# Low-part weight split for the Pool-assigned halves, moved from a GpSimd subtract to a ScalarE negated copy plus an accumulating DMA

A Trainium2 kernel in raw Bass, reviewed for correctness before it was run.

## The reference

~~~python
import math
import jax, jax.numpy as jnp
from jax import lax
import numpy as np
D_MODEL = 1024
BATCH = 1
SEQ = 512
DEPTH = 1
CHUNK = 64
N_ATTN_HEADS = 8
HEAD_DIM = 64
ATTN_WIDTH = N_ATTN_HEADS * HEAD_DIM
CONV_GROUPS = 8
CONV_WIDTH_CH = 512
CONV_K = 3
Q_BLOCK = 128
FFN_HIDDEN = int(math.ceil(8 * D_MODEL / 3 / 256) * 256)
RMS_EPS = 1e-6
_COLS = [ATTN_WIDTH, ATTN_WIDTH, ATTN_WIDTH, N_ATTN_HEADS,
         CONV_WIDTH_CH, CONV_WIDTH_CH, CONV_WIDTH_CH,
         D_MODEL, D_MODEL]
IN_COLS = sum(_COLS)
_SPLITS = list(np.cumsum(_COLS)[:-1])
def rmsnorm(x, g):
    xf = x.astype(jnp.float32)
    y = xf * lax.rsqrt(jnp.mean(xf * xf, axis=-1, keepdims=True) + RMS_EPS)
    return (y * g.astype(jnp.float32)).astype(x.dtype)
def causal_depthwise_conv(z, w):
    c = z.shape[-1]
    return lax.conv_general_dilated(
        z, w[:, None, :].astype(z.dtype), window_strides=(1,),
        padding=[(CONV_K - 1, 0)], dimension_numbers=("NWC", "WIO", "NWC"),
        feature_group_count=c)
def forgetting_attention(q, k, v, logf):
    s_len = q.shape[1]
    scale = 1.0 / math.sqrt(q.shape[-1])
    c = jnp.cumsum(logf, axis=1).transpose(0, 2, 1)
    outs = []
    for s0 in range(0, s_len, Q_BLOCK):
        s1 = s0 + Q_BLOCK
        logits = jnp.einsum("bqhd,bkhd->bhqk", q[:, s0:s1], k[:, :s1],
                            preferred_element_type=jnp.float32) * scale
        logits = logits + c[:, :, s0:s1, None] - c[:, :, None, :s1]
        qpos = jnp.arange(s0, s1)[:, None]
        kpos = jnp.arange(s1)[None, :]
        logits = jnp.where(kpos <= qpos, logits, -jnp.inf)
        p = jax.nn.softmax(logits, axis=-1)
        outs.append(jnp.einsum("bhqk,bkhd->bqhd", p.astype(v.dtype), v[:, :s1]))
    return jnp.concatenate(outs, axis=1)
def mixer(h, w_in, b_f, conv_w, w_branch, w_out):
    bsz, s_len, _ = h.shape
    proj = jnp.einsum("bsd,dn->bsn", h, w_in)
    q, k, v, f_logit, g_b, g_c, hc, gate_conv, gate_attn = jnp.split(proj, _SPLITS, axis=-1)
    ya = g_b * causal_depthwise_conv(g_c * hc, conv_w)
    shp = (bsz, s_len, N_ATTN_HEADS, HEAD_DIM)
    logf = jax.nn.log_sigmoid(f_logit.astype(jnp.float32) + b_f.astype(jnp.float32))
    yb = forgetting_attention(q.reshape(shp), k.reshape(shp), v.reshape(shp), logf)
    yb = yb.reshape(bsz, s_len, ATTN_WIDTH)
    ya_d = jnp.einsum("bsc,cd->bsd", ya, w_branch[0])
    yb_d = jnp.einsum("bsc,cd->bsd", yb, w_branch[1])
    merged = jax.nn.sigmoid(gate_conv) * ya_d + jax.nn.sigmoid(gate_attn) * yb_d
    return jnp.einsum("bsd,de->bse", merged, w_out)
def swiglu(h, w_gate_up, w_down):
    gu = jnp.einsum("bsd,df->bsf", h, w_gate_up)
    g, u = jnp.split(gu, 2, axis=-1)
    return jnp.einsum("bsf,fd->bsd", jax.nn.silu(g) * u, w_down)
def first_inputs(seed: int = 0) -> dict:
    key = jax.random.key(seed)
    ks = jax.random.split(key, 12)
    f32 = jnp.float32
    def nrm(k, shape, fan_in):
        return jax.random.normal(k, shape, f32) * (fan_in ** -0.5)
    def gain(k):
        return 1.0 + 0.05 * jax.random.normal(k, (DEPTH, D_MODEL), f32)
    return {
        "x": jax.random.normal(ks[0], (BATCH, SEQ, D_MODEL), f32),
        "norm_mix_pre": gain(ks[1]),
        "norm_mix_post": gain(ks[2]),
        "w_in": nrm(ks[3], (DEPTH, D_MODEL, IN_COLS), D_MODEL),
        "b_f": 2.0 + 0.5 * jax.random.normal(ks[4], (DEPTH, N_ATTN_HEADS), f32),
        "conv_w": nrm(ks[5], (DEPTH, CONV_K, CONV_WIDTH_CH), CONV_K),
        "w_branch": nrm(ks[6], (DEPTH, 2, ATTN_WIDTH, D_MODEL), ATTN_WIDTH),
        "w_out": nrm(ks[7], (DEPTH, D_MODEL, D_MODEL), D_MODEL),
        "norm_ffn_pre": gain(ks[8]),
        "norm_ffn_post": gain(ks[9]),
        "w_gate_up": nrm(ks[10], (DEPTH, D_MODEL, 2 * FFN_HIDDEN), D_MODEL),
        "w_down": nrm(ks[11], (DEPTH, FFN_HIDDEN, D_MODEL), FFN_HIDDEN),
    }
def first_block(x, norm_mix_pre, norm_mix_post, w_in, b_f, conv_w, w_branch, w_out,
              norm_ffn_pre, norm_ffn_post, w_gate_up, w_down):
    for l in range(DEPTH):
        h = rmsnorm(x, norm_mix_pre[l])
        m = mixer(h, w_in[l], b_f[l], conv_w[l], w_branch[l], w_out[l])
        x = x + rmsnorm(m, norm_mix_post[l])
        h = rmsnorm(x, norm_ffn_pre[l])
        f = swiglu(h, w_gate_up[l], w_down[l])
        x = x + rmsnorm(f, norm_ffn_post[l])
    return x
N_MIXERS = 2
EXPAND = 2
BRANCH = EXPAND * D_MODEL
EPS = 1e-6
DA_HEAD = 64
DA_HEADS = BRANCH // (2 * DA_HEAD)
DA_VDIM = 2 * DA_HEAD
S5_GROUP = 16
S5_GROUPS = BRANCH // S5_GROUP
S5_STATE = 64
S5_CHUNK = 128
DT_MIN = 1e-3
DT_MAX = 1e-1
def rms_norm(x, g):
    xf = x.astype(jnp.float32)
    y = xf * lax.rsqrt(jnp.mean(xf * xf, axis=-1, keepdims=True) + EPS)
    return (y * g.astype(jnp.float32)).astype(x.dtype)
def alibi_slopes(n_heads):
    return jnp.asarray(2.0 ** (-8.0 * np.arange(1, n_heads + 1) / n_heads), dtype=jnp.float32)
def lambda_init(layer_idx):
    return 0.8 - 0.6 * math.exp(-0.3 * layer_idx)
def diff_attention_layer(x, norm_g, w_in, q_norm_g, k_norm_g, lam_q1, lam_k1,
                         lam_q2, lam_k2, head_norm_g, w_out, layer_idx):
    b, s, _ = x.shape
    h = rms_norm(x, norm_g)
    q, k, v, z = jnp.split(h @ w_in, 4, axis=-1)
    q = rms_norm(q.reshape(b, s, DA_HEADS, 2, DA_HEAD), q_norm_g) * (DA_HEAD ** -0.5)
    k = rms_norm(k.reshape(b, s, DA_HEADS, 2, DA_HEAD), k_norm_g)
    v = v.reshape(b, s, DA_HEADS, DA_VDIM)
    f32 = jnp.float32
    lam_0 = lambda_init(layer_idx)
    lam = (jnp.exp(jnp.sum(lam_q1.astype(f32) * lam_k1.astype(f32)))
           - jnp.exp(jnp.sum(lam_q2.astype(f32) * lam_k2.astype(f32))) + lam_0)
    slopes = alibi_slopes(DA_HEADS)
    outs = []
    for blk in range(s // Q_BLOCK):
        q0 = blk * Q_BLOCK
        kv_len = q0 + Q_BLOCK
        qb = q[:, q0:kv_len]
        kb = k[:, :kv_len]
        vb = v[:, :kv_len]
        scores = jnp.einsum('bqhmd,bkhmd->bhmqk', qb, kb,
                            preferred_element_type=f32)
        dist = (jnp.arange(q0, kv_len)[:, None] - jnp.arange(kv_len)[None, :]).astype(f32)
        bias = jnp.where(dist >= 0, -slopes[:, None, None] * dist, -jnp.inf)
        probs = jax.nn.softmax(scores + bias[None, :, None], axis=-1)
        weights = probs[:, :, 0] - lam * probs[:, :, 1]
        outs.append(jnp.einsum('bhqk,bkhe->bqhe', weights.astype(v.dtype), vb))
    o = jnp.concatenate(outs, axis=1)
    o = rms_norm(o, head_norm_g) * (1.0 - lam_0)
    o = o.reshape(b, s, BRANCH) * jax.nn.silu(z)
    return x + o @ w_out
def _ssm_combine(e1, e2):
    a1r, a1i, b1r, b1i = e1
    a2r, a2i, b2r, b2i = e2
    return (a2r * a1r - a2i * a1i,
            a2r * a1i + a2i * a1r,
            a2r * b1r - a2i * b1i + b2r,
            a2r * b1i + a2i * b1r + b2i)
def s5_layer(x, norm_g, w_in, lam_re, lam_im, log_dt, b_re, b_im, c_re, c_im,
             d_skip, w_glu, b_glu, w_out):
    b, s, _ = x.shape
    f32 = jnp.float32
    h = rms_norm(x, norm_g)
    u, z = jnp.split(h @ w_in, 2, axis=-1)
    dt = jnp.exp(log_dt.astype(f32))[:, None]
    lr, li = lam_re.astype(f32), lam_im.astype(f32)
    mag = jnp.exp(lr * dt)
    ab_re, ab_im = mag * jnp.cos(li * dt), mag * jnp.sin(li * dt)
    den = lr * lr + li * li
    nr, ni = ab_re - 1.0, ab_im
    g_re = (nr * lr + ni * li) / den
    g_im = (ni * lr - nr * li) / den
    br, bi = b_re.astype(f32), b_im.astype(f32)
    bb_re = g_re[..., None] * br - g_im[..., None] * bi
    bb_im = g_re[..., None] * bi + g_im[..., None] * br
    cr, ci = c_re.astype(f32), c_im.astype(f32)
    n_chunks = s // S5_CHUNK
    ug = u.astype(f32).reshape(b, n_chunks, S5_CHUNK, S5_GROUPS, S5_GROUP)
    ug = jnp.moveaxis(ug, 1, 0)
    a_shape = (b, S5_CHUNK, S5_GROUPS, S5_STATE)
    a_re = jnp.broadcast_to(ab_re, a_shape)
    a_im = jnp.broadcast_to(ab_im, a_shape)
    def chunk_step(carry, u_c):
        h_re, h_im = carry
        bu_re = jnp.einsum('blgc,gpc->blgp', u_c, bb_re)
        bu_im = jnp.einsum('blgc,gpc->blgp', u_c, bb_im)
        acc_re, acc_im, st_re, st_im = lax.associative_scan(
            _ssm_combine, (a_re, a_im, bu_re, bu_im), axis=1)
        st_re = acc_re * h_re[:, None] - acc_im * h_im[:, None] + st_re
        st_im = acc_re * h_im[:, None] + acc_im * h_re[:, None] + st_im
        y = (jnp.einsum('blgp,gcp->blgc', st_re, cr)
             - jnp.einsum('blgp,gcp->blgc', st_im, ci))
        return (st_re[:, -1], st_im[:, -1]), y
    h0 = jnp.zeros((b, S5_GROUPS, S5_STATE), f32)
    _, ys = lax.scan(chunk_step, (h0, h0), ug)
    y = jnp.moveaxis(ys, 0, 1).reshape(b, s, BRANCH)
    y = y + d_skip.astype(f32) * u.astype(f32)
    y = jax.nn.gelu(y)
    y = y * jax.nn.sigmoid(y @ w_glu.astype(f32) + b_glu.astype(f32))
    y = y.astype(x.dtype) * jax.nn.silu(z)
    return x + y @ w_out
def second_inputs(seed: int = 0) -> dict:
    key = jax.random.key(seed)
    ks = jax.random.split(key, 32)
    nrm = jax.random.normal
    f32 = jnp.float32
    D, E, G, P, C = D_MODEL, BRANCH, S5_GROUPS, S5_STATE, S5_GROUP
    inp = {}
    inp['x'] = nrm(ks[0], (BATCH, SEQ, D), f32)
    inp['l0_norm_g'] = 1.0 + 0.02 * nrm(ks[1], (D,), f32)
    inp['l0_w_in'] = nrm(ks[2], (D, 4 * E), f32) * D ** -0.5
    inp['l0_q_norm_g'] = 1.0 + 0.02 * nrm(ks[3], (DA_HEAD,), f32)
    inp['l0_k_norm_g'] = 1.0 + 0.02 * nrm(ks[4], (DA_HEAD,), f32)
    inp['l0_lam_q1'] = 0.1 * nrm(ks[5], (DA_HEAD,), f32)
    inp['l0_lam_k1'] = 0.1 * nrm(ks[6], (DA_HEAD,), f32)
    inp['l0_lam_q2'] = 0.1 * nrm(ks[7], (DA_HEAD,), f32)
    inp['l0_lam_k2'] = 0.1 * nrm(ks[8], (DA_HEAD,), f32)
    inp['l0_head_norm_g'] = 1.0 + 0.02 * nrm(ks[9], (DA_VDIM,), f32)
    inp['l0_w_out'] = nrm(ks[10], (E, D), f32) * E ** -0.5
    inp['l1_norm_g'] = 1.0 + 0.02 * nrm(ks[11], (D,), f32)
    inp['l1_w_in'] = nrm(ks[12], (D, 2 * E), f32) * D ** -0.5
    n = jnp.arange(P, dtype=f32)
    inp['l1_lam_re'] = -0.5 + 0.01 * nrm(ks[13], (G, P), f32)
    inp['l1_lam_im'] = jnp.pi * n[None, :] + 0.01 * nrm(ks[14], (G, P), f32)
    inp['l1_log_dt'] = jax.random.uniform(ks[15], (G,), f32, math.log(DT_MIN), math.log(DT_MAX))
    inp['l1_b_re'] = nrm(ks[16], (G, P, C), f32) * (2.0 * C) ** -0.5
    inp['l1_b_im'] = nrm(ks[17], (G, P, C), f32) * (2.0 * C) ** -0.5
    inp['l1_c_re'] = nrm(ks[18], (G, C, P), f32) * (2.0 * P) ** -0.5
    inp['l1_c_im'] = nrm(ks[19], (G, C, P), f32) * (2.0 * P) ** -0.5
    inp['l1_d'] = 1.0 + 0.1 * nrm(ks[20], (E,), f32)
    inp['l1_w_glu'] = nrm(ks[21], (E, E), f32) * E ** -0.5
    inp['l1_b_glu'] = 0.01 * nrm(ks[22], (E,), f32)
    inp['l1_w_out'] = nrm(ks[23], (E, D), f32) * E ** -0.5
    return inp
def second_block(x, l0_norm_g, l0_w_in, l0_q_norm_g, l0_k_norm_g, l0_lam_q1, l0_lam_k1,
              l0_lam_q2, l0_lam_k2, l0_head_norm_g, l0_w_out,
              l1_norm_g, l1_w_in, l1_lam_re, l1_lam_im, l1_log_dt, l1_b_re, l1_b_im,
              l1_c_re, l1_c_im, l1_d, l1_w_glu, l1_b_glu, l1_w_out):
    mixers = [
        lambda h: diff_attention_layer(h, l0_norm_g, l0_w_in, l0_q_norm_g, l0_k_norm_g,
                                       l0_lam_q1, l0_lam_k1, l0_lam_q2, l0_lam_k2,
                                       l0_head_norm_g, l0_w_out, 0),
        lambda h: s5_layer(h, l1_norm_g, l1_w_in, l1_lam_re, l1_lam_im, l1_log_dt,
                           l1_b_re, l1_b_im, l1_c_re, l1_c_im, l1_d, l1_w_glu,
                           l1_b_glu, l1_w_out),
    ]
    for i in range(DEPTH):
        x = mixers[i % N_MIXERS](x)
    return x
def setup_inputs(seed=0):
    out = dict(first_inputs(seed))
    for name, value in second_inputs(seed + 1).items():
        if name != "x":
            out[name + "_2"] = value
    return out
def reference(
    x, norm_mix_pre, norm_mix_post, w_in, b_f, conv_w, w_branch, w_out, norm_ffn_pre,
    norm_ffn_post, w_gate_up, w_down, l0_norm_g_2, l0_w_in_2, l0_q_norm_g_2, l0_k_norm_g_2,
    l0_lam_q1_2, l0_lam_k1_2, l0_lam_q2_2, l0_lam_k2_2, l0_head_norm_g_2, l0_w_out_2,
    l1_norm_g_2, l1_w_in_2, l1_lam_re_2, l1_lam_im_2, l1_log_dt_2, l1_b_re_2, l1_b_im_2,
    l1_c_re_2, l1_c_im_2, l1_d_2, l1_w_glu_2, l1_b_glu_2, l1_w_out_2,
):
    x = first_block(
        x, norm_mix_pre, norm_mix_post, w_in, b_f, conv_w, w_branch, w_out, norm_ffn_pre,
        norm_ffn_post, w_gate_up, w_down,
    )
    return second_block(
        x, l0_norm_g_2, l0_w_in_2, l0_q_norm_g_2, l0_k_norm_g_2, l0_lam_q1_2, l0_lam_k1_2,
        l0_lam_q2_2, l0_lam_k2_2, l0_head_norm_g_2, l0_w_out_2, l1_norm_g_2, l1_w_in_2,
        l1_lam_re_2, l1_lam_im_2, l1_log_dt_2, l1_b_re_2, l1_b_im_2, l1_c_re_2, l1_c_im_2,
        l1_d_2, l1_w_glu_2, l1_b_glu_2, l1_w_out_2,
    )
_drawn_inputs = setup_inputs
def setup_inputs(seed=0):
    import zlib
    import numpy as np
    out = dict(_drawn_inputs(seed))
    spreads = {}
    factors = {'l0_norm_g_2': 5.251,
     'l0_q_norm_g_2': 8.0,
     'l0_k_norm_g_2': 8.0,
     'l0_lam_q1_2': 8.0,
     'l0_lam_k1_2': 8.0,
     'l0_lam_q2_2': 38.344,
     'l0_lam_k2_2': 30.376,
     'l0_head_norm_g_2': 25.613}
    for name, (base, spread) in spreads.items():
        noise = np.random.default_rng([zlib.crc32(name.encode()), seed]).standard_normal(out[name].shape)
        drawn = base * np.exp(spread * noise) if base else spread * noise
        out[name] = __import__('jax').numpy.asarray(drawn.astype(out[name].dtype))
    for name, factor in factors.items():
        out[name] = (out[name] * factor).astype(out[name].dtype)
    return out
~~~

## The kernel before

This version passed the check below.

Parts that the change does not touch are left out, as marked.

~~~python
from contextlib import ExitStack
import concourse.bass as bass
from concourse import mybir
F32 = mybir.dt.float32
F32R = mybir.dt.float32r
ACT = mybir.ActivationFunctionType
ALU = mybir.AluOpType
AX_X = mybir.AxisListType.X
P = 128
S = 512
D = 1024
TB = S // P
KD = D // P
FF = 2816
KF = FF // P
E2 = 2048
EPS = 1e-6
MASKED = -1e37
H1 = 8
H2 = 16
LAM0 = 0.2
QSEG = [0, 128, 384, 768]
KSEG = [0, 512, 896, 1152]
CAUSAL = 1280
C_Q, C_K, C_V, C_F, C_GB, C_GC, C_HC, C_SC, C_SA = 0, 512, 1024, 1536, 1544, 2056, 2568, 3080, 4104
PJ, SB, TBK = [0, 1, 2, 3], [4, 5], [6, 7]
HI4 = SB + TBK
PROJECTIONS = {"v", "qk", "cv", "gt", "br", "wo", "bo", "gu", "gp", "dn", "pj", "w2"}
BLOCKS = ["B11", "T3", "B21", "T2", "T1", "T4", "B22"]
BANKS = [0, 1, 0, 2, 3, 4, 3]
SUMS = ["T3", "T2", "T1", "T4"]
RING = [2, 3, 6, 7, 0, 1, 4, 5]
LASTJ = 10
# ... lines 34 to 40 left out
class Half:
    def __init__(self, nk, nc, parts, special=None):
        self.nk, self.nc, self.parts, self.special = nk, nc, parts, special
        self.step = max(1, 512 // nc)
# ... lines 45 to 51 left out
def row_bc(ap, n):
    return ap.rearrange("(a d) -> a d", a=1).to_broadcast([P, n])
def kview(w, k0, nk, c0, ncols):
    return w.rearrange("(k p) n -> p k n", p=P)[:, k0:k0 + nk, c0:c0 + ncols]
def flat(t):
    return t.rearrange("p a b -> p (a b)")
class Weights:
    def __init__(self, A, ot_v):
# ... lines 60 to 119 left out
        for n, h in enumerate(self.h):
            count[n % 3] += 16 * len(h.parts)
            h.landed = count[n % 3]
    def add(self, nk, nc, parts, special=None):
        self.h.append(Half(nk, nc, parts, special))
        return len(self.h) - 1
# ... lines 126 to 131 left out
class Order:
    def __init__(self, W):
# ... lines 134 to 149 left out
        for s in self.steps:
            if s[0] == "split":
# ... lines 152 to 154 left out
                self.lo[n, c] = count[W.h[n].pool]
    def put(self, *step):
        self.steps.append(step)
    def split(self, n, upto):
# ... lines 159 to 489 left out
def build(nc, A, out, x1_d, x2_d, ot_d):
# ... lines 491 to 494 left out
    o_v = out[0].rearrange("(t p) d -> t p d", p=P)
    W = Weights(A, ot_v)
    H = W.h
    order = Order(W)
    STEPS, MM = order.steps, order.mm
    with ExitStack() as ctx:
        def sbuf(stack, name, shape, dt=F32):
            return stack.enter_context(nc.sbuf_tensor(name, shape, dt))
        def both(stack, name, shape):
            with ExitStack() as c:
                plain = sbuf(c, f"{name}_f", shape)
            return plain, sbuf(stack, name, shape, F32R)
        def sem(name):
            return ctx.enter_context(nc.semaphore(name))
        ps = [ctx.enter_context(nc.psum_tensor(f"ps{i}", [P, 512], F32)) for i in range(8)]
        ident = sbuf(ctx, "ident", [P, P])
        tab = sbuf(ctx, "tab", [P, S])
        lam = sbuf(ctx, "lam", [P, 8])
        gh = sbuf(ctx, "gh", [P, 4])
        raw = [sbuf(ctx, f"raw{i}", [P, 2048]) for i in range(3)]
        whi = [sbuf(ctx, f"whi{i}", [P, 2048], F32R) for i in range(2)]
        wlo = [sbuf(ctx, f"wlo{i}", [P, 2048], F32R) for i in range(2)]
        hth = sbuf(ctx, "hth", [P, KD, S], F32R)
        htl = sbuf(ctx, "htl", [P, KD, S], F32R)
        st = sbuf(ctx, "st", [P, 64])
        neghalf = sbuf(ctx, "neghalf", [P, 8])
        ones = sbuf(ctx, "ones", [P, 1])
        mix = ExitStack()
        gpost = sbuf(mix, "gpost", [P, D])
        gpre = sbuf(mix, "gpre", [P, D])
        qh, ql = (sbuf(mix, n, [P, 4, S], F32R) for n in ("qh", "ql"))
        kh_f, kh = both(mix, "kh", [P, 4, S])
        kl = sbuf(mix, "kl", [P, 4, S], F32R)
        g1, one_row = flat(kh_f[0:1, 0:2, :]), kh_f[0:1, 2, 0:P]
        vh, vl = (sbuf(mix, n, [P, TB, 512], F32R) for n in ("vh", "vl"))
        yah, yal = (sbuf(mix, n, [P, 4, S], F32R) for n in ("yah", "yal"))
        sx = [sbuf(mix, f"sx{i}", [P, CAUSAL]) for i in range(2)]
        bt = [sbuf(mix, f"bt{i}", [P, CAUSAL]) for i in range(2)]
        pth_f, pth = both(mix, "pth", [P, CAUSAL])
        ptl_f, ptl = both(mix, "ptl", [P, CAUSAL])
        ctb_f, ctb = both(mix, "ctb", [P, 2 * S])
        cth, ctl = ctb[0:H1, 0:S], ctb[0:H1, S:2 * S]
        id8 = sbuf(mix, "id8", [P, H1], F32R)
# ... lines 538 to 553 left out
        with ExitStack() as c:
            sh = [sbuf(c, f"sh{i}", [P, 4, 256], F32R) for i in range(4)]
            sl = [both(c, f"sl{i}", [P, 4, 256]) for i in range(4)]
            ts = [sbuf(c, f"ts{i}", [P, 4, 256]) for i in range(3)]
        sl_f, sl = [t[0] for t in sl], [t[1] for t in sl]
        guh_f, guh = both(ffn, "guh", [P, KF, S])
        gu, gul = both(ffn, "gul", [P, KF, S])
        xf = [sbuf(ffn, f"xf{i}", [P, D]) for i in range(2)]
        tf = [sbuf(ffn, f"tf{i}", [P, D]) for i in range(2)]
# ... lines 563 to 579 left out
        osq = sbuf(att, "osq", [P, S])
        v2h = [both(att, f"v2h{i}", [P, TB, 256]) for i in range(2)]
        v2l = [both(att, f"v2l{i}", [P, TB, 256]) for i in range(2)]
        zs = [sbuf(att, f"zs{i}", [P, TB, 256]) for i in range(2)]
        qkh[1] = sbuf(att, "qkh1", [P, 4, S], F32R)
# ... lines 585 to 600 left out
        QK_USED = lambda g: 12 * g + 12
        QBS = [(0, 1), (2,), (3,)]
        TILES = [[(0, qb) for qb in range(TB)], [(1, qb) for qb in range(1, TB)], [(2, 2), (2, 3), (3, 3)]]
        behind_special = {
            "ya": None, "k": None, "q": ("mm", H[W.wo - 1].done), "ya2": ("mm", H[W.wo - 1].done),
            "gu0": ("mm", H[W.dn + 7].done), "gu4": ("mm", H[W.dn + 8].done),
            "ot0": ("mm", H[W.at + 30].done), "ot1": ("mm", H[W.at + 31].done), "ot2": ("s2", QK_USED(6)),
        }
        def wide(n):
            h = H[n]
            return special[h.special] if h.special else (whi[h.slot][:, :], wlo[h.slot][:, :])
        def chunk(n, c):
            h = H[n]
            return slice(c * h.step * h.nc, min((c + 1) * h.step, h.nk) * h.nc)
        HTH, HTL = (lambda k: hth[:, k, :]), (lambda k: htl[:, k, :])
        YAH, YAL = (lambda k: yah[:, k, :]), (lambda k: yal[:, k, :])
        YBH, YBL = (lambda k: qh[:, k, :]), (lambda k: ql[:, k, :])
        MGH = lambda k: (kh if k < 4 else vh)[:, k % 4, :]
        MGL = lambda k: (kl if k < 4 else vl)[:, k % 4, :]
        GUH, GUL = (lambda k: guh[:, k, :]), (lambda k: gul[:, k, :])
        def OTH(k):
            return (hth[:, k, :] if k < 8 else qkh[0][:, k - 8, :] if k < 12 else
                    (x12[0][0][:], x12[0][1][:], qkh[1][:, 0, :], qkh[1][:, 1, :])[k - 12])
        def OTL(k):
            return (htl[:, k, :] if k < 8 else qkl[0][:, k - 8, :] if k < 12 else
                    (x12[1][0][:], x12[1][1][:], qkl[1][:, 0, :], qkl[1][:, 1, :])[k - 12])
        mm, hi, lod, lop = sem("mm"), sem("hi"), sem("lo_dve"), sem("lo_pool")
        raw_in = [sem(f"raw_in{i}") for i in range(3)]
        raw_first = [sem(f"raw_first{i}") for i in range(2)]
        g1_in, one_row_made, gk_pe, gpre_made, ssq_d = (
            sem(n) for n in ("g1_in", "one_row_made", "gk_pe", "gpre_made", "ssq_d"))
        x_in = [sem(f"x_in{i}") for i in range(4)]
        x_back = [sem(f"x_back{i}") for i in range(4)]
        x_out = [sem(f"x_out{i}") for i in range(4)]
        gpre_in, gpost_in, small_in, y_out = sem("gpre_in"), sem("gpost_in"), sem("small_in"), sem("y_out")
        xo_in = [sem(f"xo_in{i}") for i in range(4)]
        ot_out = [sem(f"ot_out{i}") for i in range(2)]
        const, ident_made, tab_made, utri_made, tab0_made, ones_made, ctb_made = (
            sem(n) for n in ("const", "ident_made", "tab_made", "utri_made", "tab0_made", "ones_made",
                             "ctb_made"))
        warm_a, sq0, var0, pow0, xn0 = (sem(n) for n in ("warm_a", "sq0", "var0", "pow0", "xn0"))
        ht_pe, ht_hi, ht_lo = sem("ht_pe"), sem("ht_hi"), sem("ht_lo")
        v_hi, v_lo, qk_hi, qk_lo = (sem(n) for n in ("v_hi", "v_lo", "qk_hi", "qk_lo"))
        wf_hi, wf_lo, id8_made, fm_pe, ft_a, ft_pe = (sem(n) for n in ("wf_hi", "wf_lo", "id8_made", "fm_pe", "ft_a", "ft_pe"))
        f_d, f_a, lam_d, lam_a, ct_pe, cq_pe, ct_hi, ct_lo, cq_d = (
            sem(n) for n in ("f_d", "f_a", "lam_d", "lam_a", "ct_pe", "cq_pe", "ct_hi", "ct_lo", "cq_d"))
        pad_made, gc_a, cv_d, ya_hi, ya_lo = (sem(n) for n in ("pad_made", "gc_a", "cv_d", "ya_hi", "ya_lo"))
        rb_pe, bias_d, sc_pe, max_d, exp_a, rec_d, pn_a, tu_pe, pt_hi, pt_lo, pv_pe, yb_hi, yb_lo = (
# ... lines 649 to 664 left out
        SMALL = 16 * 14
# ... lines 666 to 668 left out
        HT = lambda blk, tb: 8 * blk + 2 * tb + 2
        HT_ALL = lambda blk: 8 * blk + 8
        MG_ALL = 8
        SPLITS = [16, 18, 0, 2, 4, 6, 8, 10, 12, 14, 20]
        GU = lambda k: SPLITS.index(k - k % 2) + 1
        BLOCK = lambda j, p: 7 * (j - 1) + p
        COMB = lambda j, i: 7 * (j - 1) + i
        U2, U3, C22, C21, GU1, C12, GU0 = range(1, 8)
        PRODUCT = lambda j, p: MM["gp", j, p, 3]
        BANK = lambda j, p: RING[(5 * (j - 1) + BANKS[p]) % 8]
# ... lines 679 to 686 left out
        S_LO = [None, 1, None, 2, 3, None, 4]
        def slot_of(j, p):
            s = (first_slot + BLOCK(j, p)) % 4
            cs = slice(1024 * (s % 2), 1024 * (s % 2) + 1024)
            return whi[s // 2][:, cs], wlo[s // 2][:, cs]
        def b_block(j, name):
            n = W.mix + 2 * j + int(name[1]) - 1
            c = 256 * (int(name[2]) - 1)
            return raw[n % 3][:, :].rearrange("p (k n) -> p k n", n=512)[:, :, c:c + 256]
        def t_place(j, name):
            return ts[(4 * (j - 1) + SUMS.index(name)) % 3][:, :, :]
# ... lines 698 to 701 left out
        MIX_DONE = H[W.mix - 1].done
        DN_DONE = H[W.dn + 11].done
# ... lines 704 to 716 left out
                 m0=lambda tb: MM["dn", 0, 5, tb, 0]),
        ]
        BO = lambda blk, tb: MM["bo", blk, 1, tb, 2]
        BSQ = lambda blk, tb, i: 12 * blk + (tb + 1 if i == 0 else 4 + 2 * tb + i)
        BVAR = lambda blk, tb, i: 12 * blk + 3 * tb + i
        BPOW = lambda blk, tb, i: 8 * blk + 2 * tb + i
        TG = lambda blk, tb, i: 8 * blk + 2 * tb + 1 + i
        XN = lambda blk, tb: 4 * blk + tb + 1
        RES = lambda blk, tb: 4 * blk + tb + 1
        block = ctx.enter_context(nc.Block())
        @block.tensor
        def _(e):
            pe = Once(e)
            free = {}
            def claim(b):
                for s, v in free.pop(b, ()):
                    pe.wait_ge(s, v)
            def three(n, o, c0, nat, xh, xl, kx, tok, first, last, kts, i0):
                h = H[n]
                wh, wl = wide(n)
                for kt in kts[i0:i0 + 2]:
                    pe.wait_ge(lop if h.pool else lod, order.lo[n, kt // h.step])
                    a, z = first and kt == kts[0], last and kt == kts[-1]
                    k, base = kx + kt - kts[0], kt * h.nc + c0
                    ah, al = xh(k)[:, tok], xl(k)[:, tok]
                    if nat:
                        cs = slice(base, base + min(512, h.nc))
                        e.matmul(o, ah, wh[:, cs], start=a, stop=False)
                        e.matmul(o, al, wh[:, cs], start=False, stop=False)
                        m = e.matmul(o, ah, wl[:, cs], start=False, stop=z)
                    else:
                        cs = slice(base, base + P)
                        e.matmul(o, wh[:, cs], ah, start=a, stop=False)
                        e.matmul(o, wh[:, cs], al, start=False, stop=False)
                        m = e.matmul(o, wl[:, cs], ah, start=False, stop=z)
                return m
            R4, R8 = range(4), range(8)
            EVERY = slice(0, S)
            for s in STEPS:
                kind, a = s[0], s[1:]
                if kind == "gk":
                    pe.wait_ge(g1_in, 16)
                    pe.wait_ge(one_row_made, 1)
# ... lines 760 to 916 left out
                elif kind == "bo":
                    blk, i, tb, i0 = a
                    E = ends[blk]
# ... lines 920 to 970 left out
                elif kind == "dn":
# ... lines 972 to 978 left out
                    three(n, ps[b][:, :], 0, True, GUH, GUL, k0, slice(P * tb, P * tb + P), i == 0, c == 0 and i == 5,
                          range(H[n].nk), i0).then_inc(mm, 1)
                    free[b] = [(tg_d, TG(1, tb, c))]
                elif kind == "pj":
# ... lines 983 to 1057 left out
                elif kind == "w2":
# ... lines 1059 to 1062 left out
                    if i0 == 0:
                        if k < 3:
                            pe.wait_ge(lod, order.lo[W.ot[k], 3])
                        if k in (0, 3):
                            claim(b)
# ... lines 1068 to 1072 left out
        def _(e):
            act = Once(e)
            def copy(out, in_, **how):
                return e.activation(out, in_, ACT.Copy, **how)
            for tb in (0, 1):
                e.dma_start(xs0[tb][:, 512:D], x_v[tb][:, 512:D]).then_inc(x_in[tb], 16)
            for kt in (1, 3):
                e.dma_start(raw[0][:, 512 * kt:512 * kt + 512], kview(A["w_in"][0], kt, 1, C_V, 512)[:, 0, :]).then_inc(
                    raw_first[kt // 2], 16)
            act.wait_ge(const, 1)
            e.activation(st[:, 62:63], neghalf[:, 0:1], ACT.Exp).then_inc(warm_a, 1)
            for s in STEPS:
                kind, a = s[0], s[1:]
                if kind == "split":
                    n, c = a
                    h, cs = H[n], chunk(n, c)
                    if n == 0:
                        act.wait_ge(raw_first[c // 2], 32)
                    else:
                        act.wait_ge(raw_in[n % 3], h.landed)
                    if c == 0:
                        if h.special and behind_special[h.special]:
                            by, v = behind_special[h.special]
                            act.wait_ge(named[by], v)
                        elif h.behind is not None:
                            act.wait_ge(mm, h.behind)
                    copy(wide(n)[0][:, cs], raw[n % 3][:, cs]).then_inc(hi, 1)
                elif kind == "normed":
                    tb, = a
                    if tb != 1:
                        act.wait_ge(x_in[tb], 32 if tb < 2 else 16)
                        act.wait_ge(warm_a, 1)
                        act.wait_ge(sq0, max(0, tb - 1))
                        e.activation(bt[1][:, 0:D], xs0[tb], ACT.Square, accum_out=st_at(8 * tb)).then_inc(sq0, 1)
                    if tb == 0:
                        for i in range(2):
                            act.wait_ge(gk_pe, i + 1)
                            copy(gpre[:, 512 * i:512 * i + 512], ps[PJ[i]][:, :]).then_inc(gpre_made, 1)
                elif kind == "ht":
                    blk, tb = a
                    for i in range(2):
                        b = ([SB, TBK][i][tb % 2], [PJ, HI4][i][tb])[blk > 0]
                        act.wait_ge(ht_pe, 8 * blk + 2 * tb + i + 1)
                        copy(hth[:, 4 * i:4 * i + 4, P * tb:P * tb + P],
                             ps[b][:, :].rearrange("p (k t) -> p k t", k=4)).then_inc(ht_hi, 1)
                elif kind == "vo":
                    tb, = a
                    act.wait_ge(mm, MM["v", 1, tb, 2])
                    copy(vh[:, tb, :], ps[PJ[tb]][:, :]).then_inc(v_hi, 1)
                elif kind == "wf":
                    act.wait_ge(small_in, SMALL)
                    copy(wf2[:, :, 0:H1], wfv).then_inc(wf_hi, 1)
                    act.wait_ge(ident_made, 1)
                    copy(id8[:], ident[:, 0:H1]).then_inc(id8_made, 1)
                elif kind == "qko":
                    which, j = a
                    act.wait_ge(mm, MM["qk", which, 1, j, 2])
                    if which:
                        act.wait_ge(mm, H[3].done)
                    copy((qh, kh)[which][:, j, :], ps[PJ[j]][:, :], scale=(0.125, 1.0)[which]).then_inc(qk_hi, 1)
                elif kind == "fm":
                    act.wait_ge(fm_pe, 1)
                    copy(cv[0:2 * H1, :], ps[TBK[1]][0:2 * H1, :]).then_inc(ft_a, 1)
                elif kind == "ft":
                    act.wait_ge(f_d, 2)
                    e.activation(fe[:], fx[:], ACT.Abs).then_inc(f_a, 1)
                    act.wait_ge(f_a, 1)
                    e.activation(fe[:], fe[:], ACT.Exp, scale=-1.0).then_inc(f_a, 1)
                    act.wait_ge(f_a, 2)
                    e.activation(fe[:], fe[:], ACT.Ln, bias=1.0).then_inc(f_a, 1)
# ... lines 1143 to 1145 left out
                elif kind == "ct":
                    act.wait_ge(ct_pe, 1)
                    act.wait_ge(ctb_made, 1)
                    copy(cth, ps[TBK[1]][0:H1, :], scale=-1.0).then_inc(ct_hi, 1)
                elif kind == "gains1":
                    act.wait_ge(ht_lo, HT_ALL(0))
                    e.dma_start(gpost[:], row_bc(A["norm_mix_post"][0], D)).then_inc(gpost_in, 16)
                    e.dma_start(gpre[:], row_bc(A["norm_ffn_pre"][0], D)).then_inc(gpre_in, 16)
                elif kind == "cvo":
                    j, t = a
                    if t == 0:
# ... lines 1157 to 1161 left out
                        else:
                            act.wait_ge(ya_lo, j)
                        copy(zt[:, 2:S + 2], ps[PJ[0]][:, :]).then_inc(gc_a, 1)
                    elif t == 2:
                        act.wait_ge(cv_d, 5 * j + 5)
                        copy(yah[:, j, :], cv[:]).then_inc(ya_hi, 1)
                elif kind == "sc":
                    j, ev, b0, b1 = a
# ... lines 1170 to 1175 left out
                elif kind == "dv":
                    j, ev = a
                    for h in (2 * j, 2 * j + 1):
                        for qb in QBS1[ev]:
                            sl, c = sx[h % 2][:, QSEG[qb]:QSEG[qb] + P * (qb + 1)], 4 * (h % 2) + qb
                            act.wait_ge(rec_d, AT1(h, qb))
                            copy(sl, sl, scale=rl[:, c:c + 1]).then_inc(pn_a, 1)
                elif kind == "tu":
                    h, kb, b = a
# ... lines 1185 to 1187 left out
                    act.wait_ge(pv_pe, h)
                    copy(pth[:, KSEG[kb]:KSEG[kb] + n], ps[b][:, 0:n]).then_inc(pt_hi, 1)
                elif kind == "pv":
                    h, b = a
                    j, r = h // 2, slice(64 * (h % 2), 64 * (h % 2) + 64)
                    act.wait_ge(pv_pe, h + 1)
                    act.wait_ge(sc_pe, SC1(h, 2))
                    copy(qh[r, j, :], ps[b][r, :]).then_inc(yb_hi, 1)
                elif kind == "th":
                    j, i, m2 = a
# ... lines 1198 to 1202 left out
                    e.activation(sx[i][:, 512 * m2:512 * m2 + 512], ps[PJ[2 * i + m2]][:, :], ACT.Tanh,
                                 scale=0.5).then_inc(tanh_a, 1)
                elif kind == "mg":
                    j, m2 = a
                    k = 2 * j + m2
                    act.wait_ge(mg_d, 3 * k + 3)
                    act.wait_ge(yb_lo, H1)
                    copy(MGH(k), bt[0][:, 512 * m2:512 * m2 + 512], scale=0.5).then_inc(mg_hi, 1)
                elif kind == "bsq":
                    blk, = a
                    E = ends[blk]
# ... lines 1214 to 1249 left out
                elif kind == "hl":
                    to, i = a
                    act.wait_ge(s_d, (2, 4, 5, 6)[i])
                    copy(sh[to][:, :, :], sl_f[to][:, :, :]).then_inc(s_hi, 1)
                elif kind == "ws":
                    j, p = a
# ... lines 1256 to 1263 left out
                    else:
                        act.wait_ge(mm, H[W.mix - 2 if b < 2 else W.mix + 1].done)
                    copy(four(slot_of(j, p)[0]), block_of(j, p)).then_inc(blk_hi, 1)
                elif kind == "gx":
                    j, p = a
                    o = ps[BANK(j, p)][:, :]
                    if p == 0:
# ... lines 1271 to 1273 left out
                        else:
                            act.wait_ge(gm_d, 2)
                        copy(p1_t, o).then_inc(snap_a, 1)
                    elif p == 2:
                        act.wait_ge(mm, PRODUCT(j, 2))
# ... lines 1279 to 1284 left out
                elif kind == "gs":
# ... lines 1286 to 1290 left out
                    if k >= 2:
                        act.wait_ge(comb_d, COMB(k // 2, GU0))
                    copy(guh[:, k:k + 2, :], gu[:, k:k + 2, :]).then_inc(gu_hi, 1)
                elif kind == "gains2":
                    act.wait_ge(ht_lo, HT_ALL(1))
# ... lines 1296 to 1303 left out
                elif kind == "qt":
# ... lines 1305 to 1312 left out
                    for i in range(2):
                        copy(qkh[g % 2][:, 2 * i:2 * i + 2, P * tb:P * tb + P], bv[:, 2 * i:2 * i + 2, :],
                             scale=gh[:, 2 + i:3 + i]).then_inc(qk2_hi, 1)
                elif kind == "vz":
                    g, tb = a
# ... lines 1318 to 1321 left out
                    else:
# ... lines 1323 to 1325 left out
                        act.wait_ge(mm, AT1_DONE)
                    copy(v2h[g % 2][:, tb, :], ps[PJ[tb]][:, 0:256]).then_inc(vz_a, 1)
                    e.activation(zs[g % 2][:, tb, :], ps[PJ[tb]][:, 256:512], ACT.Tanh, scale=0.5).then_inc(vz_a, 1)
                elif kind == "s2":
                    h, ev, b0, b1 = a
# ... lines 1331 to 1337 left out
                elif kind == "cb":
# ... lines 1339 to 1341 left out
                    act.wait_ge(rec2_d, 2 * (4 * h + qb) + 2)
                    copy(p1, p1, scale=rl2[:, c + 1:c + 2]).then_inc(p1_a, 1)
                elif kind == "t2":
                    h, i, b = a
# ... lines 1346 to 1348 left out
                    act.wait_ge(mm, AT1_DONE)
                    copy(pth2[:, KSEG[i]:KSEG[i] + n], ps[b][:, 0:n]).then_inc(pt2_hi, 1)
                elif kind == "p2":
                    h, b = a
                    act.wait_ge(p2_pe, h + 1)
                    act.wait_ge(to_pe, h)
                    act.wait_ge(ot_d2, h)
                    copy(oc[:], ps[b][:, :]).then_inc(oc_a, 1)
                    e.activation(osq[:], ps[b][:, :], ACT.Square).then_inc(oc_a, 1)
                elif kind == "to":
# ... lines 1359 to 1362 left out
                    else:
                        if h >= 14:
                            act.wait_ge(s2_pe, QK_USED(7))
                        else:
                            act.wait_ge(qt_pe, 32)
                        copy(OTH(h), ots[h % 2][:]).then_inc(ot_hi, 1)
                elif kind == "xb":
                    for tb in a[0]:
# ... lines 1371 to 1380 left out
        def _(e):
            dve = Once(e)
            def lower(out, src, hi_part):
                return e.tensor_tensor(out, src, hi_part.bitcast(F32), ALU.subtract)
            def lower_scaled(out, src, scale, hi_part):
                return e.scalar_tensor_tensor(out, src, scale, hi_part.bitcast(F32), ALU.mult, ALU.subtract)
            def times_gain(blk, tb, i):
                E = ends[blk]
# ... lines 1389 to 1401 left out
            def scaled(blk, tb):
                E = ends[blk]
# ... lines 1404 to 1408 left out
            for s in STEPS:
                kind, a = s[0], s[1:]
                if kind == "split" and not H[a[0]].pool:
                    n, c = a
                    cs = chunk(n, c)
                    whole_hi, whole_lo = wide(n)
                    dve.wait_ge(hi, order.hi[n, c])
                    lower(whole_lo[:, cs], raw[n % 3][:, cs], whole_hi[:, cs]).then_inc(lod, 1)
                elif kind == "normed":
                    tb, = a
# ... lines 1419 to 1456 left out
                elif kind == "ft":
# ... lines 1458 to 1466 left out
                    dve.wait_ge(f_d, 2)
                    e.scalar_tensor_tensor(logf[:], fx[:], 0.0, fe[:], ALU.min, ALU.subtract).then_inc(f_d, 1)
                elif kind == "lam":
                    dve.wait_ge(small_in, SMALL)
# ... lines 1471 to 1477 left out
                    dve.wait_ge(lam_a, 1)
                    e.tensor_tensor(lam[:, 4:5], lam[:, 3:4], lam[:, 2:3], ALU.subtract).then_inc(lam_d, 1)
                    dve.wait_ge(lam_d, 4)
                    e.tensor_scalar(lam[:, 5:6], lam[:, 4:5], -LAM0, None, ALU.add).then_inc(lam_d, 1)
# ... lines 1482 to 1606 left out
                elif kind == "hs":
                    dve.wait_ge(af_p, 1)
                    for t in range(2):
                        a21 = ps[PJ[2 + t]][:, :].rearrange("p (k t) -> p k t", k=4)
                        tok = slice(P * t, P * t + P)
                        dve.wait_ge(ht_pe, HT(1, 2 + t))
                        e.tensor_tensor(sl_f[2][:, :, tok], sl_f[0][:, :, tok], a21, ALU.subtract).then_inc(s_d, 1)
                    for t in range(2):
                        a22 = ps[HI4[2 + t]][:, :].rearrange("p (k t) -> p k t", k=4)
                        tok = slice(P * t, P * t + P)
                        dve.wait_ge(s_d, t + 1)
                        e.tensor_tensor(sl_f[1][:, :, tok], a22, sl_f[2][:, :, tok], ALU.subtract).then_inc(s_d, 1)
                    dve.wait_ge(s_d, 4)
                    e.tensor_tensor(sl_f[0][:, :, :], sl_f[1][:, :, :], sl_f[0][:, :, :], ALU.add).then_inc(s_d, 1)
                    dve.wait_ge(af_p, 2)
                    e.tensor_tensor(sl_f[3][:, :, :], sl_f[3][:, :, :], sl_f[1][:, :, :], ALU.subtract).then_inc(s_d, 1)
                elif kind == "hl":
                    to, i = a
# ... lines 1625 to 1632 left out
                elif kind == "gx":
# ... lines 1634 to 1645 left out
                    elif p == 5:
                        dve.wait_ge(mm, PRODUCT(j, 5))
                        e.tensor_tensor(c21_t, u3_t, o, ALU.subtract).then_inc(comb_d, 1)
                    elif p == 6:
                        dve.wait_ge(sg1_a, j)
# ... lines 1651 to 1759 left out
        def _(e):
# ... lines 1761 to 1767 left out
                   allow_small_or_imprecise_dtypes=True).then_inc(const, 1)
            e.memset(ones[:], 1.0).then_inc(ones_made, 1)
            pool.wait_ge(const, 3)
            e.affine_select(out=ident[:], in_=ident[:], compare_op=ALU.not_equal, fill=1.0, base=0, pattern=[[-1, P]],
                            channel_multiplier=1).then_inc(ident_made, 1)
            e.affine_select(out=tab[:], in_=tab[:], compare_op=ALU.is_ge, fill=MASKED, base=384, pattern=[[-1, S]],
                            channel_multiplier=1).then_inc(tab_made, 1)
            e.memset(utri[:], 1.0).then_inc(utri_made, 1)
            pool.wait_ge(utri_made, 1)
            e.affine_select(out=utri[:], in_=utri[:], compare_op=ALU.is_ge, fill=0.0, base=0, pattern=[[1, S]],
                            channel_multiplier=-1).then_inc(utri_made, 1)
            e.memset(tab0[:], 0.0).then_inc(tab0_made, 1)
            pool.wait_ge(tab0_made, 1)
            e.affine_select(out=tab0[:], in_=tab0[:], compare_op=ALU.is_ge, fill=MASKED, base=384, pattern=[[-1, S]],
                            channel_multiplier=1).then_inc(tab0_made, 1)
            e.memset(ctb[:].bitcast(F32), 0.0).then_inc(ctb_made, 1)
            for s in STEPS:
                kind, a = s[0], s[1:]
                if kind == "split" and H[a[0]].pool:
                    n, c = a
                    cs = chunk(n, c)
                    whole_hi, whole_lo = wide(n)
                    pool.wait_ge(hi, order.hi[n, c])
                    e.tensor_tensor(whole_lo[:, cs], raw[n % 3][:, cs], whole_hi[:, cs].bitcast(F32),
                                    ALU.subtract).then_inc(lop, 1)
                elif kind == "normed":
                    tb, = a
                    pool.wait_ge(var0, tb + 1)
                    power(st_at(8 * tb + 1), 1).then_inc(pow0, 1)
                elif kind == "pad":
                    pool.wait_ge(ct_pe, 1)
                    pool.wait_ge(cq_pe, 1)
                    e.memset(zt[:, 0:2], 0.0).then_inc(pad_made, 1)
                elif kind == "ch":
                    blk, tb = a
                    pool.wait_ge(bvar_d, BVAR(blk, tb, 2))
                    power(st_at(8 * tb + 5), 1).then_inc(bpow_p, 1)
                    pool.wait_ge(bvar_d, BVAR(blk, tb, 3))
                    power(st_at(8 * tb + 1), 1).then_inc(bpow_p, 1)
                elif kind == "hs":
                    pool.wait_ge(ht_lo, HT(1, 1))
                    pool.wait_ge(mm, MIX_DONE)
                    for q in range(2):
                        ks = slice(4 * q, 4 * q + 4)
                        e.tensor_tensor(sl_f[3 * q][:, :, :], hth[:, ks, 0:256].bitcast(F32),
                                        htl[:, ks, 0:256].bitcast(F32), ALU.add).then_inc(af_p, 1)
                elif kind == "wt":
# ... lines 1815 to 1823 left out
                    pool.wait_ge(t_p, q)
                    a0, a1, op = ((b_block(j, "B22"), b_block(j, "B12"), ALU.subtract),
                                  (t_place(j, "T3"), b_block(j, "B11"), ALU.add),
                                  (b_block(j, "B12"), b_block(j, "B11"), ALU.subtract),
                                  (t_place(j, "T2"), b_block(j, "B21"), ALU.subtract))[i]
                    e.tensor_tensor(t_place(j, SUMS[i]), a0, a1, op).then_inc(t_p, 1)
                elif kind == "qn":
# ... lines 1831 to 1845 left out
                    h, b, c = a
                    rb = hn[:, 4:8].rearrange("p (a d) -> p a d", d=1).to_broadcast([P, TB, P])
                    pool.wait_ge(hvar_d, h + 1)
                    pool.wait_ge(to_pe, h)
                    e.tensor_tensor(hn[:, 4:8], hn[:, 0:4], neghalf[:, 0:4], ALU.pow).then_inc(hpow_p, 1)
                    pool.wait_ge(hpow_p, h + 1)
                    pool.wait_ge(vz_d, 8 * (h // 2) + 8)
                    e.tensor_tensor(og[:], zs[(h // 2) % 2][:, :, P * (h % 2):P * (h % 2) + P], rb,
                                    ALU.mult).then_inc(og_p, 1)
        @block.sync
        def _(e):
            sp = Once(e)
            def load(n):
                h = H[n]
                if n >= 3:
                    q, j = H[n - 3], (n - 3 - W.mix) // 2
                    if 1 <= j <= LASTJ:
                        odd = (n - 3 - W.mix) % 2
                        sp.wait_ge(blk_lo, BLOCK(j, 6 if odd else 0) + 1)
                        sp.wait_ge(t_p, 4 * (j - 1) + (4 if odd else 3))
                    else:
                        sp.wait_ge(lop if q.pool else lod, order.lo[n - 3, (q.nk - 1) // q.step])
                if n in W.ot.values():
                    for k in range(2):
                        sp.wait_ge(ot_out[k], 16 * (2 * (list(W.ot.values()).index(n)) + 2))
                rv = raw[n % 3][:, 0:h.nk * h.nc].rearrange("p (k n) -> p k n", n=h.nc)
                for c, nk, k0, src in h.parts:
                    e.dma_start(rv[:, k0:k0 + nk, c:c + src.shape[2]], src).then_inc(raw_in[n % 3], 16)
            e.dma_start(g1, A["norm_mix_pre"]).then_inc(g1_in, 16)
            for tb in (0, 1):
                e.dma_start(xs0[tb][:, 0:512], x_v[tb][:, 0:512]).then_inc(x_in[tb], 16)
            for kt in (0, 2):
                e.dma_start(raw[0][:, 512 * kt:512 * kt + 512], kview(A["w_in"][0], kt, 1, C_V, 512)[:, 0, :]).then_inc(
                    raw_first[kt // 2], 16)
            for tb in (2, 3):
                e.dma_start(xs0[tb], x_v[tb]).then_inc(x_in[tb], 16)
            load(1)
            load(2)
            e.dma_start(wfr[:].rearrange("p (k n) -> p k n", n=H1),
                        kview(A["w_in"][0], 0, 8, C_F, H1)).then_inc(small_in, 16)
            e.dma_start(bfb[:], row_bc(A["b_f"][0], H1)).then_inc(small_in, 16)
            for j in range(3):
                e.dma_start(cwt[:, :, j:j + 1].rearrange("p c a -> p (c a)"),
# ... lines 1889 to 1899 left out
            for s in STEPS:
                if s[0] == "yo" and s[2] == 3:
                    _, c, _, tb = s
                    cs = slice(512 * c, 512 * c + 512)
                    sent += 1
                    sp.wait_ge(yo_d, 8 + sent)
                    e.dma_start(o_v[tb][:, cs], xo[tb][:, cs]).then_inc(y_out, 16)
            sp.wait_ge(y_out, 16 * sent)
            for t in range(TB):
                sp.wait_ge(x_out[t], 32)
            for t in range(2):
                sp.wait_ge(ot_out[t], 16 * 6)
NAMES = ["x", "norm_mix_pre", "norm_mix_post", "w_in", "b_f", "conv_w", "w_branch", "w_out", "norm_ffn_pre",
         "norm_ffn_post", "w_gate_up", "w_down", "l0_norm_g_2", "l0_w_in_2", "l0_q_norm_g_2", "l0_k_norm_g_2",
         "l0_lam_q1_2", "l0_lam_k1_2", "l0_lam_q2_2", "l0_lam_k2_2", "l0_head_norm_g_2", "l0_w_out_2"]
def kernel(**inputs):
# ... lines 1916 to 1920 left out
    for name in NAMES:
        a = np.ascontiguousarray(inputs[name])
        arrays[f"in_{name}"] = a
        A[name] = nc.dram_tensor(f"in_{name}", a.shape, F32, kind="ExternalInput").ap()
    out = nc.dram_tensor("out_dram", (1, S, D), F32, kind="ExternalOutput").ap()
    x1_d = nc.dram_tensor("x1_dram", (S, D), F32, kind="Internal").ap()
    x2_d = nc.dram_tensor("x2_dram", (S, D), F32, kind="Internal").ap()
    ot_d = nc.dram_tensor("ot_dram", (E2, S), F32, kind="Internal").ap()
# ... lines 1929 to 1932 left out
~~~

## The change

The change takes the elementwise subtract that makes the low part of a weight off the GpSimd cores. For each Pool-assigned chunk, ScalarE writes the float32r rounding of the weight into the high tile and the negated rounding into the low tile. An accumulating DMA on the GpSimd queue then adds the raw weight, which leaves raw minus high. Waits on `lop` are scaled by 16, because a DMA now increments it.

~~~diff
--- before.py
+++ after.py
@@ -512,9 +512,10 @@
         lam = sbuf(ctx, "lam", [P, 8])
         gh = sbuf(ctx, "gh", [P, 4])
         raw = [sbuf(ctx, f"raw{i}", [P, 2048]) for i in range(3)]
         whi = [sbuf(ctx, f"whi{i}", [P, 2048], F32R) for i in range(2)]
-        wlo = [sbuf(ctx, f"wlo{i}", [P, 2048], F32R) for i in range(2)]
+        wlo = [both(ctx, f"wlo{i}", [P, 2048]) for i in range(2)]
+        wlo_f, wlo = [t[0] for t in wlo], [t[1] for t in wlo]
         hth = sbuf(ctx, "hth", [P, KD, S], F32R)
         htl = sbuf(ctx, "htl", [P, KD, S], F32R)
         st = sbuf(ctx, "st", [P, 64])
         neghalf = sbuf(ctx, "neghalf", [P, 8])
@@ -623,9 +624,9 @@
                     (x12[0][0][:], x12[0][1][:], qkh[1][:, 0, :], qkh[1][:, 1, :])[k - 12])
         def OTL(k):
             return (htl[:, k, :] if k < 8 else qkl[0][:, k - 8, :] if k < 12 else
                     (x12[1][0][:], x12[1][1][:], qkl[1][:, 0, :], qkl[1][:, 1, :])[k - 12])
-        mm, hi, lod, lop = sem("mm"), sem("hi"), sem("lo_dve"), sem("lo_pool")
+        mm, hi, lod, lop, neg_hi = sem("mm"), sem("hi"), sem("lo_dve"), sem("lo_pool"), sem("neg_hi")
         raw_in = [sem(f"raw_in{i}") for i in range(3)]
         raw_first = [sem(f"raw_first{i}") for i in range(2)]
         g1_in, one_row_made, gk_pe, gpre_made, ssq_d = (
             sem(n) for n in ("g1_in", "one_row_made", "gk_pe", "gpre_made", "ssq_d"))
@@ -734,9 +735,9 @@
             def three(n, o, c0, nat, xh, xl, kx, tok, first, last, kts, i0):
                 h = H[n]
                 wh, wl = wide(n)
                 for kt in kts[i0:i0 + 2]:
-                    pe.wait_ge(lop if h.pool else lod, order.lo[n, kt // h.step])
+                    pe.wait_ge(lop if h.pool else lod, (16 if h.pool else 1) * order.lo[n, kt // h.step])
                     a, z = first and kt == kts[0], last and kt == kts[-1]
                     k, base = kx + kt - kts[0], kt * h.nc + c0
                     ah, al = xh(k)[:, tok], xl(k)[:, tok]
                     if nat:
@@ -1096,8 +1097,10 @@
                             act.wait_ge(named[by], v)
                         elif h.behind is not None:
                             act.wait_ge(mm, h.behind)
                     copy(wide(n)[0][:, cs], raw[n % 3][:, cs]).then_inc(hi, 1)
+                    if h.pool:
+                        copy(wide(n)[1][:, cs], raw[n % 3][:, cs], scale=-1.0).then_inc(neg_hi, 1)
                 elif kind == "normed":
                     tb, = a
                     if tb != 1:
                         act.wait_ge(x_in[tb], 32 if tb < 2 else 16)
@@ -1785,12 +1788,10 @@
                 kind, a = s[0], s[1:]
                 if kind == "split" and H[a[0]].pool:
                     n, c = a
                     cs = chunk(n, c)
-                    whole_hi, whole_lo = wide(n)
-                    pool.wait_ge(hi, order.hi[n, c])
-                    e.tensor_tensor(whole_lo[:, cs], raw[n % 3][:, cs], whole_hi[:, cs].bitcast(F32),
-                                    ALU.subtract).then_inc(lop, 1)
+                    pool.wait_ge(neg_hi, order.lo[n, c])
+                    e.dma_start(wide(n)[1][:, cs].bitcast(F32), raw[n % 3][:, cs], accum_op=ALU.add).then_inc(lop, 16)
                 elif kind == "normed":
                     tb, = a
                     pool.wait_ge(var0, tb + 1)
                     power(st_at(8 * tb + 1), 1).then_inc(pow0, 1)
@@ -1863,9 +1864,9 @@
                         odd = (n - 3 - W.mix) % 2
                         sp.wait_ge(blk_lo, BLOCK(j, 6 if odd else 0) + 1)
                         sp.wait_ge(t_p, 4 * (j - 1) + (4 if odd else 3))
                     else:
-                        sp.wait_ge(lop if q.pool else lod, order.lo[n - 3, (q.nk - 1) // q.step])
+                        sp.wait_ge(lop if q.pool else lod, (16 if q.pool else 1) * order.lo[n - 3, (q.nk - 1) // q.step])
                 if n in W.ot.values():
                     for k in range(2):
                         sp.wait_ge(ot_out[k], 16 * (2 * (list(W.ot.values()).index(n)) + 2))
                 rv = raw[n % 3][:, 0:h.nk * h.nc].rearrange("p (k n) -> p k n", n=h.nc)
~~~

## The check

The check is the build for the chip, then a run in the instruction-level simulator with its race detector on. The run must end, and the outputs must be finite and agree with the reference within bounds. The ways it can end:

A. it passes
B. a data race: two accesses to the same memory (SBUF, PSUM or DRAM) that nothing orders, a PSUM bank conflict among them
C. a semaphore race: a wait that different increments can meet, or an increment or clear that is not ordered with a wait and can change what the wait sees
D. deadlock or hang: instructions wait on each other for ever, whether the build finds the cycle, the simulator stops, or the run times out
E. NaN or inf turns up in an output or on the way
F. wrong values: finite, but they differ from the reference by more than the check allows
G. a read of memory that was never written or still holds another tile's data, or an access out of bounds
H. the build refuses the kernel: no space, an operand or instruction that the hardware rules do not allow, or a check of the builder such as low-precision accumulation
I. the chip stops the program with an error

## The review, before the run

**Dtype of the low tile (least trusted).** `wlo` is float32r and is a matmul operand in `three` (`wl[:, cs]`). The old writer was a `tensor_tensor` with a float32r output, so it rounded. The new last writer is `e.dma_start(wide(n)[1][:, cs].bitcast(F32), raw[n % 3][:, cs], accum_op=ALU.add)`. It stores plain fp32 bits in a tensor that float32r matmuls read.

The kernel elsewhere avoids plain fp32 writes under a float32r tensor's own name. `both()` allocates a plain tensor, frees it, and places a float32r tensor at the same address. `sl_f`, `guh_f` and `kh_f` (which holds the DMA-loaded `g1`) all come from it. A bitcast would be simpler, and it is used freely for reads. This suggests that the build refuses an unrounded producer of a float32r matmul operand.

The change creates `wlo_f` with the same helper and then never uses it; the DMA names `wlo` through a bitcast. The counter-example is `e.memset(ctb[:].bitcast(F32), 0.0)`, which passed. That is a constant zero, though, and may be exempt.

**Semaphore `lop`.** A full half has 2048 columns in chunks of 512, so four DMAs each add 16 to `lop`. Pool waits only `pool.wait_ge(neg_hi, order.lo[n, c])` before each one. Nothing makes DMA v finish before DMA v+1 is issued.

In a full half, ScalarE needs two 512-element copies per chunk, roughly 0.6 µs each, so chunks can become ready about 1.2 µs apart. The Trainium skill's page "DMA: Bandwidth & Descriptors" gives a fixed cost of about 2 µs per DMA, so neighbours overlap. The tensor engine waits for 16·v in the middle of this stream. The same page says that 16 engines each post +1, and that two in-flight DMAs sharing a semaphore can fill each other's count.

For example, 15 increments from DMA 1 plus one from DMA 2 satisfy `lop >= 16` while a share of chunk 0 is missing. The rest of the kernel avoids this: `raw_in` is per slot, `x_in` per tile, `ot_out` per buffer, and `y_out` is waited on only at its total. If the build accepts the kernel, this is the next likely failure.

**Counts.** `neg_hi` rises once per Pool chunk in the step order that `order.lo` counts, so its waits match. Both visible `lop` waits, in `three` and in `load`, carry the factor `(16 if ... pool else 1)`. An unscaled wait in unseen lines would be a fault, but the diff appears to cover all uses.

**Reuse of the low slot.** ScalarE now writes the low slot after `act.wait_ge(mm, h.behind)` or the special wait at `c == 0`. The matmuls that guard the high tile also read the low one, so the write-after-read is closed.

**Reuse of `raw`.** `load(n)` waits for 16 times the last chunk's count of half n-3. The negated copy and the DMA read are both behind it, apart from the shared-count weakness.

**DMA rules.** Accumulation requires the GpSimd queue, which is used. Both sides are fp32, so there is no cast, and each row is a contiguous run. The accumulate reads a destination that ScalarE has already written, so no uninitialised bytes are read.

**Space.** `both` frees the plain tensor before the second allocation, so peak SBUF is unchanged. One semaphore is added. Descriptor scratch for GpSimd DMAs depends on unseen lines.

**Numerics.** Rounding is symmetric under negation, so the low tile starts at exactly minus the high part and the sum is raw minus high. Its unrounded tail is far below any tolerance.

**Deadlock.** ScalarE feeds Pool, Pool's DMA feeds the tensor engine and sync, and no new backward edge appears.

Chances: A 8%, B 7%, C 31%, D 2%, E 1%, F 3%, G 2%, H 45%, I 1%.

Forecast: H

## The result

The version failed with a semaphore race.

~~~text
SemaphoreRace: PE (I-478) waits for semaphore $103 lo_pool >= 16, which can be met by Pool (I-13233) (incremented it to 16) and also by Pool (I-13237) (incremented it to 48): on hardware the wait may pass after either.
~~~

## Why

**The fault.** The Pool split now ends in a DMA that raises `lop` by 16:

`pool.wait_ge(neg_hi, order.lo[n, c])`
`e.dma_start(wide(n)[1][:, cs].bitcast(F32), raw[n % 3][:, cs], accum_op=ALU.add).then_inc(lop, 16)`

`lop` is the semaphore named `lo_pool`. The only wait in that branch is on `neg_hi`, which ScalarE raises after its negated copy. The branch does not wait for the previous DMA to finish before the next is issued. Several DMAs can therefore be in flight, all counting on one semaphore.

The reader is the tensor engine, in `three`:

`pe.wait_ge(lop if h.pool else lod, (16 if h.pool else 1) * order.lo[n, kt // h.step])`

`order.lo` counts Pool chunks, so the first gives 16, the second 32 and the third 48. "`lo_pool >= 16`" is the wait for the first Pool chunk. As every increment is 16, the Pool instruction that "incremented it to 48" is the third. Nothing orders that third DMA after the first has landed or after the tensor engine has passed its wait. The value 16 then no longer identifies the first DMA, which is what the message says.

Before the change, `lop` rose by 1 at the end of each Pool `tensor_tensor`, in a fixed order on one engine, and that version passed. Keeping the running count while making the producer a DMA removed the order that gave the count its meaning. Scaling the waits by 16 corrected the numbers but could not restore that order.

The wait in `load`, `(16 if q.pool else 1) * order.lo[n - 3, (q.nk - 1) // q.step]`, is an intermediate total too and has the same weakness. The run stopped at the tensor engine's wait.

**Repair.** No repair is shown. The smallest one supported here (not run) goes before the `dma_start`:

`pool.wait_ge(lop, 16 * (order.lo[n, c] - 1))`

Each DMA is then issued only when all earlier ones have fully counted. While the total lies between 16(v−1) and 16v, only DMA v can be raising it, so every wait for 16v, on the tensor engine and in `load`, has one meaning. This is a cure, not a silencing of the checker. It costs overlap, since each DMA's fixed time is now exposed on Pool's queue. It adds no cycle visible in the printed code: Pool waits on its own earlier DMA, which needs nothing later. A semaphore per in-flight slot would keep the overlap, but the `lop` waits would need new counts.

**What has nothing to do with it.** `neg_hi` is raised by 1 from one in-order engine and matches `order.lo`. `wlo` through `both` and the unused `wlo_f` change only names and allocation. The factors of 16 are arithmetically right.

**What is not settled.** The message names the third increment and not the second; the evidence does not show why. As the check is described, the build comes before the simulator's run, so it very likely accepted the accumulating DMA into a float32r tensor, though no build output is shown. Whether the values would agree with the reference once the order is restored is not shown either.

## On a chip

Yes, harm is possible: the Trainium skill's page "DMA: Bandwidth & Descriptors" says that two in-flight DMAs sharing a semaphore can fill each other's count, and reports stale partitions seen that way on trn2. By the code, a stale share of the low tile still holds the negated high part, so `ah` times `wl` would cancel `ah` times `wh` for those weights, a large error rather than lost precision. That this kernel's timing would bring it about is not shown by any run.

## The review in hindsight

The review named the cause and gave it 31%, but forecast H at 45%. Under "Semaphore `lop`" it had the chain: Pool waits only on `neg_hi`, "Nothing makes DMA v finish before DMA v+1 is issued", and the tensor engine waits for 16·v mid-stream. No line of code closed that suspicion.

The step that went wrong for this DMA is "This suggests that the build refuses an unrounded producer of a float32r matmul operand." That rule was inferred from the habit of using `both()`; no skill page states it. The review found a line against it, `e.memset(ctb[:].bitcast(F32), 0.0)`, in a version that passed, and set it aside as "may be exempt". `cth` and `ctl` are slices of that same float32r `ctb`, so a plain fp32 write under a float32r name was already accepted once. It did not prove that a DMA would be accepted, but it left the build refusal as a guess beside a race worked out from quoted lines.

The review also argued overlap from copy times and the 2 µs fixed cost. For this check the missing wait was enough, because the message concerns which increments can meet the wait, not how long they take. Its example used the second DMA, while the tool named the increment to 48; that does not make the example wrong.

## What to carry to other kernels

When a producer changes from an engine instruction to a DMA, multiplying its waits by 16 is not enough. One engine's in-order increments, where nothing else raises the semaphore, give each running total one meaning; DMAs in flight together do not. For every wait on an intermediate total, find the line that keeps the first DMA on that semaphore that the total does not count from being issued before all the DMAs that it counts have fully counted, or give each in-flight slot its own semaphore and check in the same way that the slot's next load is not issued before the DMAs of its last one have fully counted.
